# A change to a kernel

A Trainium2 kernel in raw Bass. Each change is traced through the code before it is run; then its result is given, and at the end why.

## The inputs

From the reference program:

~~~python
D_MODEL = 1024
BATCH = 1
SEQ = 512
DEPTH = 1
D_INNER = D_MODEL
M_WIDTH = D_INNER // 2
M_HEADS = 4
M_HEAD_DIM = M_WIDTH // M_HEADS
H_WIDTH = D_INNER - M_WIDTH
H_GROUPS = 8
HYENA_ORDER = 2
N_DIR = 2
CHUNK = 128
FILTER_EMB = 33
FILTER_HIDDEN = 64
N_SIN = 3
DECAY_TARGET = 1e-2
FAST_DECAY_PCT = 0.3
SLOW_DECAY_PCT = 1.5
D_FF = 4 * D_MODEL
N_GATE = 2 * N_DIR * M_HEADS
EPS = 1e-6
OFF_MQ = 0
OFF_MK = OFF_MQ + M_WIDTH
OFF_HV = OFF_MK + M_WIDTH
OFF_HX1 = OFF_HV + H_WIDTH
OFF_HX2 = OFF_HX1 + H_WIDTH
N_CONV = OFF_HX2 + H_WIDTH
OFF_MV = N_CONV
OFF_MO = OFF_MV + M_WIDTH
OFF_GATE = OFF_MO + M_WIDTH
N_IN = OFF_GATE + N_GATE
CHUNK_2 = 64
HEAD_DIM = 64
POOL_WINDOWS = (2, 4, 8, 16)
POOL_WIDTH = D_MODEL // 4
POOL_GROUP = POOL_WIDTH // len(POOL_WINDOWS)
DSA_WIDTH = 3 * D_MODEL // 8
DSA_HEADS = DSA_WIDTH // HEAD_DIM
FOX_WIDTH = 3 * D_MODEL // 8
FOX_HEADS = FOX_WIDTH // HEAD_DIM
MIX_WIDTH = POOL_WIDTH + DSA_WIDTH + FOX_WIDTH
IDX_HEADS = 8
IDX_DIM = 32
def setup_inputs(seed=0):
    out = dict(first_inputs(seed))
    for name, value in second_inputs(seed + 1).items():
        if name != "x":
            out[name + "_2"] = value
    return out
def setup_inputs(seed=0):
    import zlib
    import numpy as np
    out = dict(_drawn_inputs(seed))
    spreads = {}
    factors = {'norm_g_2': 8.0, 'pool_scale_2': 4.036, 'fox_bf_2': 2.813, 'final_g_2': 2.805}
    for name, (base, spread) in spreads.items():
        noise = np.random.default_rng([zlib.crc32(name.encode()), seed]).standard_normal(out[name].shape)
        drawn = base * np.exp(spread * noise) if base else spread * noise
        out[name] = __import__('jax').numpy.asarray(drawn.astype(out[name].dtype))
    for name, factor in factors.items():
        out[name] = (out[name] * factor).astype(out[name].dtype)
    return out
~~~

## The kernel

This version passes the check below. Parts that the changes do not touch are left out, as marked.

~~~python
from contextlib import ExitStack
import numpy as np
import concourse.bass as bass
from concourse import mybir
F32 = mybir.dt.float32
F32R = mybir.dt.float32r
ALU = mybir.AluOpType
ACT = mybir.ActivationFunctionType
AX_X = mybir.AxisListType.X
P = 128
S = 512
NT = S // P
D = 1024
ND = D // P
# ... lines 15 to 23 left out
DFF = 4 * D
NFF = DFF // P
# ... lines 26 to 36 left out
GF = 32
# ... lines 38 to 46 left out
ROW_MLP_PRE = ROW_MIX_PRE + ND
ROW_MLSTM_W = ROW_MLP_PRE + ND
ROW_HYENA_W = ROW_MLSTM_W + MH
ROW_NORM2 = ROW_HYENA_W + MH
ROW_POOL = ROW_NORM2 + ND
N_ROWS = ROW_POOL + PW // P
def weight_groups():
    def ch(n0, cols):
        return [(("cv", n0 + j), "ch", P * j, P) for j in range(cols // P)]
    def tok(name, c0, n):
        return [((name, t), f"tok{t}", c0, n) for t in range(NT)]
    def many(name, cols, c0=0):
        return [((name, j), "ch", c0 + P * j, P) for j in range(cols // P)]
    return {
# ... lines 61 to 65 left out
        "mv": ("w_in", OFF_MV, 512, tok("mv", 0, 512)),
        "mo": ("w_in", OFF_MO, 512, tok("mo", 0, 512)),
        "out0": ("w_out", 0, 512, tok("mx00", 0, 512)),
        "out1": ("w_out", 512, 512, tok("mx01", 0, 512)),
# ... lines 70 to 72 left out
        "fg": ("w_in_2", OFF_FG, AW + AH, tok("fg", 0, AW + AH)),
        "fv": ("w_in_2", OFF_FV, AW, tok("fv", 0, AW)),
        "dq": ("w_in_2", OFF_DQ, AW, many("dq", AW)),
        "dk": ("w_in_2", OFF_DK, AW, many("dk", AW)),
        "dv": ("w_in_2", OFF_DV, AW, tok("dv", 0, AW)),
        "dg": ("w_in_2", OFF_DG, AW, tok("dg", 0, AW)),
        "pool": ("w_in_2", 0, 512, many("pv", PW) + many("pg", PW, PW)),
        "fin0": ("w_out_2", 0, 512, tok("fx0", 0, 512)),
        "fin1": ("w_out_2", 512, 512, tok("fx1", 0, 512)),
    }
GROUPS = weight_groups()
GROUP_ORDER = ["hv", "hx1", "hx2", "mq", "mk", "mv", "mo", "out0", "out1", "index", "fq", "fk", "fg", "fv",
               "dq", "dk", "dv", "pool", "dg", "fin0", "fin1"]
K_ORDER = {"out0": (4, 5, 6, 7, 0, 1, 2, 3), "fin0": (0, 1, 6, 7, 2, 5, 3, 4)}
N_BEFORE = 9
UP = 4 * N_BEFORE
DOWN = UP + NFF
PIECE = {g: 4 * n + (2 * NFF if n >= N_BEFORE else 0) for n, g in enumerate(GROUP_ORDER)}
CHANNELS = {"out0": [("yT", j) for j in range(ND)],
# ... lines 92 to 96 left out
def psum_order():
    def group(g):
        return [name for name, *_ in GROUPS[g][3]]
    def turned(lo, hi):
        return [("cvT", n) for n in range(lo, hi)]
# ... lines 102 to 116 left out
    o += begin(3) + end(2) + [("yT", j) for j in range(MH, ND)] + end(3)
    o += group("out0") + [("yT", j) for j in range(MH)] + group("out1") + norm(1)
    o += [("ff1", f) for f in range(NFF)] + [("ff2", n) for n in range(2 * NT)]
# ... lines 120 to 133 left out
    o += [("mT", 2)] + group("fin1")
# ... lines 135 to 151 left out
def constants():
# ... lines 153 to 161 left out
    lo, hi = np.log(1e-2) / 1.5, np.log(1e-2) / 0.3
    deltas = np.abs(np.linspace(lo, hi, HALF, dtype=f32))
# ... lines 164 to 180 left out
    }
def build_program(nc, a, out):
    BANK = bank_table()
    with ExitStack() as ctx:
        def sb(name, shape, dtype=F32):
            return ctx.enter_context(nc.sbuf_tensor(name, shape, dtype))
        def sem(name):
            return ctx.enter_context(nc.semaphore(name))
        raw = sb("raw_weights", [P, 2, 2048])
        wh, wl = sb("weight_high", [P, 2, 1024], F32R), sb("weight_low", [P, 2, 1024], F32R)
        xh, xl = sb("x_high", [P, ND, S], F32R), sb("x_low", [P, ND, S], F32R)
        x = sb("x", [P, NT, D])
        masks = sb("masks", [P, 4, P])
        ident, cut_after, causal, chunk_bias = (masks[:, n, :] for n in range(4))
        colv = sb("colv", [P, N_ROWS])
        fcol = sb("fcol", [FHID, 6])
        row_bc = sb("row_bc", [P, D])
        rows_c = sb("rows_c", [ND2, S + ND2 + 2])
        chunk_reset = rows_c[:, 0:S]
        ident8 = rows_c[:, S:S + ND2]
        is_f, is_b = rows_c[:, S + ND2:S + ND2 + 1], rows_c[:, S + ND2 + 1:]
        gbias = sb("gbias", [ND2, 2])
        fbias = sb("fbias", [AH, 1])
        ones8 = sb("ones8", [ND2, P])
        one_col = sb("one_col", [P, 1])
        minus_half = sb("minus_half", [P, NT * HG])
        sumsq = sb("sumsq", [P, 6, 2, NT])
        rstd = sb("rstd", [P, 6, NT])
        sumsq_h, rstd_h = sb("sumsq_h", [P, NT * HG]), sb("rstd_h", [P, NT * HG])
        sumsq_m, rstd_m = sb("sumsq_m", [P, MH, NT]), sb("rstd_m", [P, MH, NT])
        gcol = sb("gcol", [P, 4, NT, ND2])
        decay = sb("decay", [P, ND2, NT])
        m_start = sb("m_start", [ND2, NT + 1])
        dec8 = sb("dec8", [ND2, NT])
        dblk = sb("dblk", [ND2, ND2, NT])
        den = sb("den", [P, 2, NT])
        gate_w = sb("gate_w", [P, ND, 16])
        gate_wh, gate_wl = sb("gate_high", [P, ND, GF + ND2], F32R), sb("gate_low", [P, ND, GF + ND2], F32R)
        iw = sb("iw", [P, NT, IH])
        fgate_tok = sb("fgate_tok", [P, NT, AH])
        top8 = sb("top8", [P, 8])
        smax = sb("smax", [P, 3, NT])
# ... lines 223 to 229 stand in the diff
            n = int(np.prod(shape))
            o = int(round(kb * 256))
            assert o + n <= main_kb * 256, (kb, shape)
            v = main[0:parts, o:o + n]
            if len(shape) == 2:
                v = v.rearrange("p (a b) -> p a b", b=shape[1])
            if len(shape) == 3:
                v = v.rearrange("p (a b c) -> p a b c", b=shape[1], c=shape[2])
            return v
        spec = [[at(16 * q + 8 * c, NT, S) for c in range(2)] for q in range(2)]
        dft_out = at(32, 2, NF, S)
        dft_in = at(40, 2, NT, S // 2)
        tap_sum = [at(48, NT, S), at(64, NT, S)]
        tap_dif = [at(56, NT, S), at(72, NT, S)]
        sig = [at(48, NT, S), at(56, NT, S), at(64, NT, S)]
        r_e, r_lf = (at(72 + 2 * n, S, parts=ND2) for n in range(2))
        wave_tmp = [at(76 + 2 * n, S) for n in range(2)]
        conv_buf = [at(80 + 2 * n, S) for n in range(8)]
        conv = {n: conv_buf[n % 8 if n >= 8 else (n + 4) % 8] for n in range(NCT)}
        proj = x[:, 0:2, :].rearrange("p a b -> p (a b)").rearrange("p (n c) -> p n c", n=4)
        kT, qT = at(80, MH, S), at(88, MH, S)
        r_den, r_in, r_w, r_m = (at(96 + 2 * n, S, parts=ND2) for n in range(4))
        wave = [at(96 + 2 * n, S) for n in range(2)]
        wave_minus = [[at(kb + 2 * n, S) for n in range(2)] for kb in (100, 108)]
        filt_w4, window, window_b = at(0, 2 * S * 2, parts=FHID), at(16, NT, S), at(24, S)
        hidden = at(26, S, parts=FHID)
        taps_b = [at(28 + 2 * n, S) for n in range(2)]
        sin_arg, sin_turn = at(48, S, parts=FHID), at(50, S, parts=FHID)
        zT = at(52, S, parts=EMB)
        filt_w = [at(54, FHID, parts=EMB), at(54.25, FHID, parts=FHID), at(54.5, FHID, parts=FHID)]
        colrows, frows = at(55, P, parts=N_ROWS), at(55.5, FHID, parts=6)
        xn_first = at(80, NT, D)
        turned = [at(96 + 2 * n, S) for n in range(4)]
        v1 = at(0, NT, MH * (P + 1)).rearrange("p t (h c) -> p t h c", h=MH)
        ktok = [at(52 + 2 * n, NT, P) for n in range(2)]
        kw = [[[at(kb + 1.5 * d + 0.5 * c, P) for c in range(3)] for d in range(2)] for kb in (104, 48)]
        wts = [[at(kb + 2 * d, NT, P) for d in range(2)] for kb in (8.25, 32)]
        state = [[at(kb + 1.75 * d, 3, P + 1) for d in range(2)] for kb in (12.25, 36)]
        inter = [at(kb, NT, P + 1) for kb in (16, 39.5)]
        nd = [at(kb, NT, P + 1) for kb in (18.25, 41.75)]
        hm = at(24, NT, HALF)
        o_gate = x[:, 0:2, :].rearrange("p a b -> p (a b)").rearrange("p (t c) -> p t c", t=NT)
        x_rows = x[0:ND2, 2:4, :].rearrange("p a b -> p (a b)").rearrange("p (t c) -> p t c", c=S)
        r_a, r_b, r_i, r_f = (x_rows[:, n, :] for n in range(4))
        sq_h, sq_m = at(96, NT, HALF), at(72, NT, HALF)
        act = at(0, NFF, S)
# ... lines 276 to 282 stand in the diff
        rdot = [at(18 + 2 * n, S) for n in range(2)]
        qkT = {"fq": at(22, 3, S), "fk": at(28, 3, S), "dq": at(34, 3, S), "dk": at(40, 3, S)}
        vtok = {"f": at(46, NT, AW), "d": at(52, NT, AW)}
        gtok = {"f": at(58, NT, AW), "d": at(22, NT, AW)}
        otok = {"f": at(64, NT, AW), "d": at(46, NT, AW)}
        prob = [at(70 + 5 * n, 10 * P) for n in range(3)]
        probT = [at(85 + 5 * n, 10, P) for n in range(2)]
        nf_bc = [at(95 + 2 * n, S) for n in range(2)]
        f_f, f_a, f_n = (at(99 + 2 * n, S, parts=AH) for n in range(3))
        pvT, pgT = at(12, 2, S), at(16, 2, S)
        win = [at(28 + 2 * n, S) for n in range(3)] + [at(0, S)]
        inv_count = at(2, 2, S)
        pooled = [at(99 + 2 * n, S) for n in range(2)]
        def beside(*kbs):
            return [main_split[:, kb * 256:kb * 256 + 1024] for kb in kbs]
        SIDE = {PIECE["out1"]: beside(32, 36), PIECE["out1"] + 1: beside(40, 44),
# ... lines 299 to 305 stand in the diff
        raw_loaded = [sem(f"raw_loaded{n}") for n in range(2)]
        high_ready, split_ready = sem("high_ready"), sem("split_ready")
        piece_used = sem("piece_used")
        xh_ready, xl_ready = sem("xh_ready"), sem("xl_ready")
        act_high, act_split = sem("act_high"), sem("act_split")
        (ld_cols, ld_masks, ld_fcols, ld_filter, ld_filt_w4, ld_window, ld_dft, ld_rows, ld_gate, ld_fb, ld_mix_post,
         ld_mlp_post, ld_final, ld_pool, ld_count, stored) = (sem("ld_" + n) for n in (
             "cols masks fcols filter filt_w4 window dft rows gate fb mix_post mlp_post final pool count stored").split())
        dve_step, act_step, pool_step = sem("dve_step"), sem("act_step"), sem("pool_step")
        consts_set, v1_ones = sem("consts_set"), sem("v1_ones")
        ld_x = [sem(f"ld_x{t}") for t in range(NT)]
        sumsq_ready = [sem(f"sumsq_ready{s}") for s in range(6)]
        rstd_ready = [sem(f"rstd_ready{s}") for s in range(6)]
        rstd_h_ready, rstd_m_ready = sem("rstd_h_ready"), sem("rstd_m_ready")
        x_ready, xn_ready = sem("x_ready"), sem("xn_ready")
        sin_arg_ready, hidden_ready, taps_ready = (sem(n) for n in "sin_arg_ready hidden_ready taps_ready".split())
        conv_ready, q_ready, k_silu, k_ready = (sem(n) for n in "conv_ready q_ready k_silu k_ready".split())
        wave_used, minus_ready, mirror_ready, spec_ready, skip_ready, long_ready = (
            sem(n) for n in "wave_used minus_ready mirror_ready spec_ready skip_ready long_ready".split())
        gate_w_ready, gate_abs, softplus_ready, exp_args, exps_ready, rows_ready, dblk_ready = (
            sem(n) for n in "gate_w_ready gate_abs softplus_ready exp_args exps_ready rows_ready dblk_ready".split())
        kw_ready, first_state, p_ready, h_ready = (sem(n) for n in "kw_ready first_state p_ready h_ready".split())
        sq_h_ready, gsum_h_ready, yn_h_ready = (sem(n) for n in "sq_h_ready gsum_h_ready yn_h_ready".split())
        gated, sumsq_m_ready, yn_m_ready = sem("gated"), sem("sumsq_m_ready"), sem("yn_m_ready")
        act_ready = sem("act_ready")
        rdot_used = sem("rdot_used")
        sel_ready = sem("sel_ready")
        fgate_abs, fsoft_ready, nf_ready = sem("fgate_abs"), sem("fsoft_ready"), sem("nf_ready")
        smax_ready, prob_ready, og_ready = (sem(n) for n in "smax_ready prob_ready og_ready".split())
        win_ready, pool_w_ready = sem("win_ready"), sem("pool_w_ready")
        out_ready = sem("out_ready")
        def full(eng, name):
            b, k = BANK[name]
            eng.wait_ge(bank_full[b], k + 1)
            return ps[b]
        def free(ins, name):
            return ins.then_inc(bank_free[BANK[name][0]], 1)
        def taken(eng, name):
            b, k = BANK[name]
            eng.wait_ge(bank_free[b], k + 1)
        CONV = {n: (n - 8) % NCT + 1 for n in range(NCT)}
        def counts(n):
            if PIECE["out1"] <= n < DOWN or n >= PIECE["fin1"]:
                return False
            return n < DOWN + NFF - 4 if DOWN <= n < DOWN + NFF else n % 4 < 3
        counted = np.cumsum([counts(n) for n in range(4 * len(GROUP_ORDER) + 2 * NFF)]).tolist()
        def used(eng, n):
            if counts(n):
                eng.wait_ge(piece_used, counted[n])
            elif UP <= n < DOWN:
                full(eng, ("ff1", n - UP))
            elif DOWN <= n < DOWN + NFF:
                full(eng, ("ff2", 2 * NT - 1))
            else:
                g = [g for g in GROUP_ORDER if PIECE[g] <= n < PIECE[g] + 4][0]
                full(eng, GROUPS[g][3][-1][0])
        def place_free(eng, n):
            before = [m for m in range(n % 2, n, 2) if m not in SIDE]
            if n not in SIDE and before:
                used(eng, before[-1])
        def piece_shape(n):
            split = SIDE[n] if n in SIDE else [w[:, n % 2, :] for w in (wh, wl)]
            if UP <= n < DOWN + NFF:
                return raw[:, n // 2 % 2, n % 2 * D:(n % 2 + 1) * D], split
            cols = [GROUPS[g][2] for g in GROUP_ORDER if PIECE[g] <= n < PIECE[g] + 4][0]
            return (raw[:, n // 2 % 2, 0:4 * cols].rearrange("p (k c) -> p k c", k=4)[:, n % 2 * 2:n % 2 * 2 + 2, :],
                    [w[:, 0:2 * cols].rearrange("p (k c) -> p k c", k=2) for w in split])
        def low_part(eng, n):
            src, (hi, lo) = piece_shape(n)
            eng.wait_ge(high_ready, n + 1)
            eng.tensor_tensor(lo, src, hi.bitcast(F32), ALU.subtract).then_inc(split_ready, 1)
# ... lines 377 to 399 left out
        def _(sp):
# ... lines 401 to 405 left out
            def weights(g):
# ... lines 407 to 409 left out
                ks = K_ORDER.get(g, range(ND))
                for half in range(2):
                    u = PIECE[g] // 2 + half
# ... lines 413 to 464 left out
            with sp.Fori(0, NFF // 4) as i:
                for j in range(2):
                    sp.wait_ge(split_ready, 4 * i + (UP + 2 * j - 2))
                    for c in range(2):
                        sp.dma_start(raw[:, j, c * D:(c + 1) * D].rearrange("p (k n) -> p k n", k=ND),
                                     w_up[:, :, bass.ds(i * 512 + (2 * j + c) * P, P)]).then_inc(raw_loaded[j], 16)
            w_down = a["w_mlp_out"].rearrange("(f p) n -> f p n", p=P)
            for f in range(0, NFF, 2):
                u = (DOWN + f) // 2
# ... lines 474 to 496 left out
        def _(pe):
# ... lines 498 to 508 left out
            def product(o, left, right, start, stop):
                (lh, ll), (rh, rl) = left, right
                pe.matmul(o, lh, rh, start=start, stop=False)
                pe.matmul(o, lh, rl, start=False, stop=False)
                return pe.matmul(o, ll, rh, start=False, stop=stop)
            def project(g, pieces=range(4)):
                ks = K_ORDER.get(g, range(ND))
                for i in pieces:
                    n = PIECE[g] + i
                    pe.wait_ge(split_ready, n + 1)
                    w = piece_shape(n)[1]
                    for name, kind, c0, cols in GROUPS[g][3]:
# ... lines 521 to 523 left out
                        for kk in range(2):
                            k = ks[2 * i + kk]
                            part = [v[:, kk, c0:c0 + cols] for v in w]
                            if kind == "ch":
                                o, left, right = bank[0:cols, :], part, (xh[:, k, :], xl[:, k, :])
                            else:
                                tok = slice(int(kind[3:]) * P, (int(kind[3:]) + 1) * P)
                                o, left, right = bank[:, 0:cols], (xh[:, k, tok], xl[:, k, tok]), part
                            mm = product(o, left, right, i + kk == 0, i == 3 and kk == 1)
# ... lines 533 to 536 left out
            def project_by_tile(g, between):
# ... lines 538 to 540 left out
                for t, name in enumerate(names):
                    tok = slice(t * P, (t + 1) * P)
                    for i in range(4):
                        n = PIECE[g] + i
                        pe.wait_ge(split_ready, n + 1)
                        w = piece_shape(n)[1]
                        for kk in range(2):
                            k = 2 * i + kk
                            mm = product(ps[BANK[name][0]][:, :], (xh[:, k, tok], xl[:, k, tok]), [v[:, kk, :] for v in w],
                                         k == 0, k == ND - 1)
# ... lines 551 to 562 left out
            def project_index(i, cols, tokens):
                g = "index"
                n = PIECE[g] + i
                pe.wait_ge(split_ready, n + 1)
                w = piece_shape(n)[1]
                for name, kind, c0, width in GROUPS[g][3]:
# ... lines 569 to 571 left out
                    for kk in range(2):
                        k = 2 * i + kk
                        part = [v[:, kk, c0:c0 + width] for v in w]
                        mm = product(bank[0:width, cols], part, (xh[:, k, cols], xl[:, k, cols]), k == 0, k == ND - 1)
# ... lines 576 to 618 left out
            for k in range(ND):
                mm = product(o[0:GF + ND2, :], (gate_wh[:, k, :], gate_wl[:, k, :]), (xh[:, k, :], xl[:, k, :]),
                             k == 0, k == ND - 1)
# ... lines 622 to 646 left out
            def turn_conv(lo):
                for n in range(lo, lo + 4):
# ... lines 649 to 765 left out
            head_begin(3)
            head_end(2)
            for j in range(MH, ND):
                turn_out(j)
            head_end(3)
            project_part("out0", 0)
            turn_out(0)
            turn_out(1)
            project_part("out0", 1)
            turn_out(2)
            project_part("out0", 2)
            turn_out(3)
            project_part("out0", 3)
            project_by_tile("out1", lambda t: turn_earlier(1, t))
            first = [BANK[("ff1", f)] for f in range(8)]
            def up_part(j, cols):
                b = first[j % 8][0]
                w = [v.rearrange("p (k n) -> p k n", k=ND) for v in piece_shape(UP + j)[1]]
                for k in range(ND):
                    mm = product(ps[b][:, cols], [v[:, k, :] for v in w], (xh[:, k, cols], xl[:, k, cols]), k == 0, k == ND - 1)
                return mm
            def project_up(j, cols, tokens):
                b, k = first[j]
                pe.wait_ge(split_ready, UP + j + 1)
                pe.wait_ge(bank_free[b], k)
                mm = up_part(j, cols)
                if tokens[0]:
                    mm.then_inc(bank_full[b], 1)
            project_renewed(1, project_up)
            at_tile[0] += NFF
            for j in range(4, 8):
                b, k = first[j]
                pe.wait_ge(split_ready, UP + j + 1)
                pe.wait_ge(bank_free[b], k)
                up_part(j, slice(0, S)).then_inc(bank_full[b], 1)
            with pe.Fori(1, NFF // 8) as i:
                for j in range(8):
                    b, k = first[j]
                    pe.wait_ge(split_ready, 8 * i + (UP + j + 1))
                    pe.wait_ge(bank_free[b], k + i)
                    up_part(8 + j, slice(0, S)).then_inc(bank_full[b], 1)
            down = [tile(("ff2", n)) for n in range(2 * NT)]
            def down_part(f, n):
# ... lines 809 to 815 stand in the diff
                pe.wait_ge(act_split, f + 1)
                if f < NFF - 4:
                    for n in range(2 * NT):
                        mm = down_part(f, n)
                    mm.then_inc(piece_used, 1)
            for n in range(2 * NT):
                for f in range(NFF - 4, NFF):
                    mm = down_part(f, n)
                made(mm, ("ff2", n))
                if n % 2 == 0:
                    turn_earlier(2, n // 2)
            project_renewed(2, project_index)
            project("fq")
            for n in (("iq", 0), ("iq", 1), ("ik", 0)):
                taken(pe, n)
            o = tile(("iw", 0))
            own = slice(ID, ID + IH)
            for t in range(NT):
                mm = pe.transpose(o[:, t * IH:(t + 1) * IH], iw_T[:, t * P:(t + 1) * P], ident[own, own])
            made(mm, ("iw", 0))
            for i, g in enumerate(("fk", "fg", None), 1):
                for h in range(IH):
                    o = tile(("ix", i, h))
                    r = ID * (h % 4)
                    made(pe.matmul(o[:, 0:(i + 1) * P], iqT[r:r + ID, h // 4, i * P:(i + 1) * P],
                                   ikT[r:r + ID, 0:(i + 1) * P], start=True, stop=True), ("ix", i, h))
                if g:
                    project(g)
            o = tile(("ff", 0))
            for t in range(NT):
                taken(pe, ("fg", t))
                mm = pe.transpose(o[0:AH, t * P:(t + 1) * P], fgate_tok[:, t, :], ident)
            made(mm, ("ff", 0))
            project("fv")
            def scores(kind, h):
                if kind == "f":
                    pe.wait_ge(nf_ready, 1)
                    made(pe.matmul(tile(("nF", h))[:, :], ident8[0:AH, h:h + 1].broadcast_to([AH, P]), f_n, start=True, stop=True), ("nF", h))
                if h % 2 == 0:
                    taken(pe, (kind + "q", h // 2))
                    taken(pe, (kind + "k", h // 2))
                r = HD * (h % 2)
# ... lines 858 to 916 left out
            project_by_tile("fin1", lambda t: None)
            assert at_tile[0] == len(order)
        @block.scalar
        def _(ac):
            done = stepper(ac, act_step)
            done_squares = []
            def square(s, half, t, source):
# ... lines 924 to 926 left out
                ac.activation(junk[s][:, m % 4, :], source, ACT.Square, scale=D ** -0.5, accum_out=sumsq[:, s, half, t:t + 1])\
# ... lines 928 to 934 left out
            def normed(s, t):
                _, n, xn = NORMS[s]
                ac.wait_ge(rstd_ready[n], t + 1)
                ac.activation(xn[:, t, :], x[:, t, :], ACT.Copy, scale=rstd[:, n, t:t + 1]).then_inc(xn_ready, 1)
            def take_norm(s, t):
                for half in range(2):
# ... lines 941 to 943 left out
                    ac.activation(xh[:, 4 * half:4 * half + 4, t * P:(t + 1) * P], v, ACT.Copy).then_inc(xh_ready, 1)
            def high(n):
                src, (hi, _) = piece_shape(n)
                ac.wait_ge(raw_loaded[n // 2 % 2], 32 * (n // 4 + 1))
                place_free(ac, n)
                ac.activation(hi, src, ACT.Copy).then_inc(high_ready, 1)
            def highs(g, *pieces):
                for i in pieces:
                    high(PIECE[g] + i)
            def renew(s, product, after):
                def square_first(t):
                    if s == 2:
                        square(2 * s - 1, 0, t, full(ac, product(t, 0))[:, :])
                square_first(0)
                for t in range(NT):
                    square(2 * s - 1, 1, t, full(ac, product(t, 1))[:, :])
# ... lines 960 to 967 left out
                high(after)
                take_norm(s, NT - 2)
                high(after + 1)
# ... lines 971 to 974 left out
            def conv_bias(n):
# ... lines 976 to 986 left out
                free(ac.activation(proj[:, n % 4, :], o, ACT.Copy), name)
            def take_turned(n):
# ... lines 989 to 991 left out
                free(ac.activation(sig[q][:, :, j * P:(j + 1) * P],
                                   full(ac, name)[:, :].rearrange("p (t c) -> p t c", t=NT), ACT.Copy), name)
# ... lines 994 to 1011 left out
            def take_even(o, name):
                free(ac.activation(o, full(ac, name)[:, :], ACT.Copy), name)
# ... lines 1014 to 1060 left out
            def take_keys(h):
# ... lines 1062 to 1066 left out
                free(ac.activation(ktok[h % 2], full(ac, name)[:, :].rearrange("p (c d) -> p c d", c=NT), ACT.Copy), name)
            def head_begin(h):
                taken(ac, ("gcol",))
                for d in range(2):
# ... lines 1071 to 1081 left out
                    ac.activation(state[h % 2][d][:, 0, :], o[:, 0:P + 1], ACT.Copy).then_inc(first_state, 1)
# ... lines 1083 to 1087 left out
            def head_end(h):
                for d in range(2):
# ... lines 1090 to 1094 left out
                    for c in range(1, NT):
                        n = c if d == 0 else NT - 1 - c
                        i = ac.activation(inter[h % 2][:, n, :], o[:, (c - 1) * (P + 1):c * (P + 1)], ACT.Copy,
                                          scale=gcol[:, 2, n, d * MH + h:d * MH + h + 1])
                    free(i, name)
            def take_out(j):
                name = ("yT", j)
                row = ROW_MLSTM_W + j if j < MH else ROW_HYENA_W + j - MH
                ac.activation(xh[:, j, :], full(ac, name)[:, :], ACT.Copy, scale=scol(row)).then_inc(xh_ready, 1)
# ... lines 1104 to 1107 left out
            for t in range(NT):
                name = ("mv", t)
                free(ac.activation(v1[:, t, :, 0:P], full(ac, name)[:, :].rearrange("p (h c) -> p h c", h=MH), ACT.Copy), name)
            head_begin(0)
            take_spectrum(1)
            take_keys(1)
            highs("mo", 2, 3)
            highs("out0", 0, 1)
            ac.wait_ge(xn_ready, NT)
            for t in range(NT):
                name = ("mo", t)
                free(ac.activation(o_gate[:, t, :], full(ac, name)[:, :], ACT.Sigmoid), name)
            head_begin(1)
            take_keys(2)
            head_end(0)
            head_begin(2)
            take_keys(3)
            head_end(1)
            square_head(0)
            head_begin(3)
            head_end(2)
            square_head(1)
            for j in range(MH, ND):
                take_out(j)
            head_end(3)
            square_head(2)
            square_head(3)
            take_out(0)
            take_out(1)
            highs("out0", 2)
            highs("out0", 3)
            take_out(2)
            take_out(3)
            highs("out1", 0, 1)
            for t in range(NT):
                square(1, 0, t, full(ac, ("mx00", t))[:, :])
            highs("out1", 2, 3)
            high(UP)
            high(UP + 1)
            renew(1, lambda t, half: ("mx01", t), UP + 2)
            first = [BANK[("ff1", f)] for f in range(8)]
            def relu_up(i, j):
                b, k = first[j]
                ac.wait_ge(bank_full[b], i + (k + 1))
                ac.wait_ge(act_ready, 8 * i + (j + 1))
                ac.activation(relu[j % 4], ps[b][:, :], ACT.Relu).then_inc(bank_free[b], 1)
            for j in range(8):
# ... lines 1155 to 1161 stand in the diff
                    ac.wait_ge(raw_loaded[(j + 2) // 2 % 2], 64 * i + 32 * ((UP + j + 2) // 4 + 1))
# ... lines 1163 to 1178 stand in the diff
                    high(DOWN + f + 2)
            ac.wait_ge(act_split, 24)
            highs("index", 0, 1, 2, 3)
            renew(2, lambda t, half: ("ff2", 2 * t + half), PIECE["fq"])
            for j in range(2):
                name = ("iq", j)
                free(ac.activation(iqT[:, j, :], full(ac, name)[:, :], ACT.Copy), name)
            name = ("ik", 0)
            o = full(ac, name)
            for r in range(4):
                ac.activation(ikT[r * ID:(r + 1) * ID, :], o[0:ID, :], ACT.Copy)
            free(ac.activation(iw_T, o[ID:ID + IH, :], ACT.Copy, scale=IH ** -0.5), name)
            def relus(i):
                for h in range(IH):
                    n = (i - 1) * IH + h
                    name = ("ix", i, h)
                    o = full(ac, name)
                    if n >= 2:
                        ac.wait_ge(rdot_used, n - 1)
                    free(ac.activation(rdot[n % 2][:, 0:(i + 1) * P], o[:, 0:(i + 1) * P], ACT.Relu), name)
            def take(g):
                for name, kind, _, _ in GROUPS[g][3]:
                    o = full(ac, name)
                    what, j = name
                    if what in ("fq", "dq"):
                        i = ac.activation(qkT[what][:, j, :], o[:, :], ACT.Copy, scale=HD ** -0.5)
                    elif what in ("fk", "dk"):
                        i = ac.activation(qkT[what][:, j, :], o[:, :], ACT.Copy)
                    elif what in ("fv", "dv"):
                        i = ac.activation(vtok[what[0]][:, j, :], o[:, 0:AW], ACT.Copy)
                    elif what in ("fg", "dg"):
                        i = ac.activation(gtok[what[0]][:, j, :], o[:, 0:AW], ACT.Silu)
                        if what == "fg":
                            i = ac.activation(fgate_tok[:, j, :], o[:, AW:AW + AH], ACT.Copy)
                    elif what == "pv":
                        ac.wait_ge(sel_ready, NT - 1)
                        i = ac.activation(pvT[:, j, :], o[:, :], ACT.Copy)
                    elif what == "pg":
                        i = ac.activation(pgT[:, j, :], o[:, :], ACT.Silu)
                    else:
                        continue
                    free(i, name)
# ... lines 1221 to 1238 left out
            def forget_rows(n, h):
# ... lines 1240 to 1242 left out
                free(ac.activation(nf_bc[n % 2], full(ac, name)[:, :], ACT.Copy), name)
# ... lines 1244 to 1252 left out
            def take_probs(n, kind, h):
                at0 = 0
                for i in range(NT):
# ... lines 1256 to 1260 left out
                    free(ac.activation(probT[n % 2][:, at0:at0 + i + 1, :],
                                       o[:, 0:(i + 1) * P].rearrange("p (s c) -> p s c", s=i + 1), ACT.Copy), name)
# ... lines 1263 to 1274 left out
            for j in range(PW // P):
                taken(ac, ("mix_pool", j))
                ac.activation(xh[:, j, :], pooled[j], ACT.Copy).then_inc(xh_ready, 1)
            def take_heads(j):
                ac.activation(xh[:, 2 + j, :], full(ac, ("mT", j))[:, :], ACT.Copy).then_inc(xh_ready, 1)
# ... lines 1280 to 1286 left out
            highs("fin1", 0, 1, 2, 3)
# ... lines 1288 to 1292 left out
        def _(ve):
# ... lines 1294 to 1304 left out
            def split_norm(s, t):
                for half in range(2):
# ... lines 1307 to 1310 left out
                    ve.tensor_tensor(xl[at_x], v, xh[at_x].bitcast(F32), ALU.subtract).then_inc(xl_ready, 1)
            def lows(g, *pieces):
                for i in pieces:
                    low_part(ve, PIECE[g] + i)
            def split_out(j):
# ... lines 1316 to 1319 left out
                free(ve.scalar_tensor_tensor(out=xl[:, j, :], in0=o[:, :], scalar=scol(row), in1=xh[:, j, :].bitcast(F32),
                                             op0=ALU.mult, op1=ALU.subtract), name)
            def sine_arg(n):
# ... lines 1323 to 1327 left out
                done(ve.tensor_scalar(sin_turn, sin_turn, MAGIC, None, ALU.subtract))
# ... lines 1329 to 1355 left out
            def short_conv(lo):
                for n in range(lo, lo + 4):
# ... lines 1358 to 1376 left out
            def add_odd(even, odd, plus, minus, sign):
# ... lines 1378 to 1380 left out
                done(ve.tensor_tensor(minus, a, b, ALU.subtract))
# ... lines 1382 to 1386 left out
            def products(q, f):
                n = NF * q + f
                up, sp = wave
                for c, (plus, minus) in enumerate(zip(wave, wave_minus[f])):
# ... lines 1391 to 1394 left out
                    ve.tensor_tensor(minus, a, b, ALU.subtract).then_inc(minus_ready, 1)
# ... lines 1396 to 1408 left out
                done(ve.tensor_tensor(k0, k0, wave_tmp[0], ALU.subtract))
            def combine(q, f):
# ... lines 1411 to 1413 left out
                for a, b in ((k1, k1m), (k0, k0m)):
                    done(ve.tensor_tensor(b, a, b, ALU.subtract))
                for a, b in ((k1, k1m), (k0, k0m)):
                    i = ve.scalar_tensor_tensor(out=a, in0=a, scalar=2.0, in1=b, op0=ALU.mult, op1=ALU.subtract)
# ... lines 1418 to 1445 left out
            done(ve.tensor_tensor(r_lf, r_lf, r_a, ALU.subtract))
            done(ve.tensor_tensor_scan(r_b, chunk_reset, r_lf, 0.0, ALU.mult, ALU.add))
            done(ve.tensor_tensor(r_e, r_e, r_b, ALU.subtract))
# ... lines 1449 to 1459 left out
            ve.tensor_tensor(chunks(r_in), m_start[:, 0:NT].rearrange("k (c o) -> k c o", o=1).broadcast_to([ND2, NT, P]),
                             chunks(r_m), ALU.subtract)
            ve.tensor_tensor(chunks(r_w), chunks(r_e), m_last.broadcast_to([ND2, NT, P]), ALU.subtract)
            ve.tensor_tensor(dec8[:, :].rearrange("k (c o) -> k c o", o=1),
                             m_start[:, 0:NT].rearrange("k (c o) -> k c o", o=1), m_last, ALU.subtract).then_inc(exp_args, 1)
# ... lines 1465 to 1583 left out
            for j in range(MH, ND):
# ... lines 1585 to 1595 left out
            def weigh(s, t, half, name, count):
                cols = slice(half * 512, (half + 1) * 512)
                ve.wait_ge(sumsq_ready[2 * s - 1], count)
                free(ve.tensor_tensor(mixed[:, t, cols], full(ve, name)[:, :], row_bc[:, cols], ALU.mult), name)
            def add(s, t):
                for _, name, _ in products_of(s, t):
                    taken(ve, name)
                ve.wait_ge(rstd_ready[2 * s - 1], t + 1)
                ve.wait_ge(ld_x[t], 32)
                for half in range(2):
                    cols = slice(half * 512, (half + 1) * 512)
                    ve.scalar_tensor_tensor(out=x[:, t, cols], in0=mixed[:, t, cols], scalar=rstd[:, 2 * s - 1, t:t + 1],
                                            in1=x[:, t, cols], op0=ALU.mult, op1=ALU.add).then_inc(x_ready, 1)
            def renew(s, after):
                def weigh_first(t):
                    if s == 2:
                        weigh(s, t, *products_of(s, t)[0])
                weigh_first(0)
                for t in range(NT):
                    weigh(s, t, *products_of(s, t)[1])
                    add(s, t)
                    if t >= 2:
                        split_norm(s, t - 2)
                    if t + 1 < NT:
                        weigh_first(t + 1)
                    if t >= 1:
                        take_norm(s, t - 1)
                low_part(ve, after)
                split_norm(s, NT - 2)
                take_norm(s, NT - 1)
                low_part(ve, after + 1)
                split_norm(s, NT - 1)
            def products_of(s, t):
                if s == 1:
                    return [(half, (f"mx0{half}", t), NT * half + t + 1) for half in range(2)]
                return [(half, ("ff2", 2 * t + half), 2 * t + half + 1) for half in range(2)]
            ve.wait_ge(ld_mix_post, 16)
            for t in range(NT):
                weigh(1, t, *products_of(1, t)[0])
            lows("out1", 2, 3)
            low_part(ve, UP)
            low_part(ve, UP + 1)
# ... lines 1638 to 1656 stand in the diff
            ve.wait_ge(ld_mlp_post, 16)
            renew(2, PIECE["fq"])
            name = ("iw", 0)
            free(ve.tensor_copy(iw[:, :, :].rearrange("p t h -> p (t h)"), full(ve, name)[:, 0:NT * IH]), name)
            taken(ve, name)
            n = 0
            for i in range(1, NT):
                w = (i + 1) * P
                sc = score[:, i - 1, 0:w]
                for h in range(IH):
                    n += 1
                    taken(ve, ("ix", i, h))
                    r = rdot[(n - 1) % 2][:, 0:w]
                    if h == 0:
                        ins = ve.tensor_scalar(sc, r, iw[:, i, h:h + 1], None, ALU.mult)
                    else:
                        ins = ve.scalar_tensor_tensor(out=sc, in0=r, scalar=iw[:, i, h:h + 1], in1=sc, op0=ALU.mult, op1=ALU.add)
                    ins.then_inc(rdot_used, 1)
                    ve.wait_ge(rdot_used, n)
                done(ve.memset(score[0:HD, i - 1, w - HD:w], LOWEST))
            def choose(lo, hi):
                rounds = TOPK // 8
                for m in range(lo, hi):
                    i, n = 1 + m // rounds, m % rounds
                    w = (i + 1) * P
                    sc, wk = score[:, i - 1, 0:w], work[:, i - 1, 0:w]
                    src = sc if n == 0 else wk
                    done(ve.max(top8[:, :], src))
                    done(ve.match_replace(wk, top8[:, :], src, TAKEN))
                    if n == rounds - 1:
                        done(ve.tensor_tensor(sc, wk, sc, ALU.is_equal))
                        ve.tensor_scalar(sc, sc, NEG, None, ALU.mult).then_inc(sel_ready, 1)
            name = ("ff", 0)
            free(ve.tensor_scalar(f_f, full(ve, name)[0:AH, :], fbias[:, :], None, ALU.add), name)
            taken(ve, name)
            ve.scalar_tensor_tensor(out=f_a, in0=f_f, scalar=-1.0, in1=f_f, op0=ALU.mult, op1=ALU.max).then_inc(fgate_abs, 1)
            done(ve.tensor_scalar(f_f, f_f, 0.0, None, ALU.min))
            ve.wait_ge(fsoft_ready, 1)
            done(ve.tensor_tensor(f_f, f_a, f_f, ALU.subtract))
            ve.tensor_tensor_scan(f_n, one_col[0:AH, :].broadcast_to([AH, S]), f_f, 0.0, ALU.mult, ALU.add).then_inc(nf_ready, 1)
            def maxima(n, kind, h):
                at0 = 0
# ... lines 1699 to 1739 left out
            for j in range(PW // P):
                ve.wait_ge(xh_ready, XH["mix_pool", j])
                ve.tensor_tensor(xl[:, j, :], pooled[j], xh[:, j, :].bitcast(F32), ALU.subtract).then_inc(xl_ready, 1)
            def split_heads(j):
# ... lines 1744 to 1746 left out
                free(ve.tensor_tensor(xl[:, 2 + j, :], o[:, :], xh[:, 2 + j, :].bitcast(F32), ALU.subtract), name)
# ... lines 1748 to 1750 left out
            ve.wait_ge(split_ready, PIECE["fin0"] + 2)
# ... lines 1752 to 1755 left out
            lows("fin1", 0, 1, 2, 3)
# ... lines 1757 to 1767 left out
        def _(po):
# ... lines 1769 to 1790 left out
            for kind in range(2):
                src = gate_w[:, :, :].rearrange("p k (d j c) -> p k d j c", d=2, j=2)[:, :, :, kind, :]
                hi, lo = (w[:, :, GF * kind:GF * kind + ND2].rearrange("p k (d c) -> p k d c", d=2) for w in (gate_wh, gate_wl))
                done(po.tensor_copy(hi, src))
                po.tensor_tensor(lo, src, hi.bitcast(F32), ALU.subtract).then_inc(gate_w_ready, 1)
            n = 0
            for q in range(2):
                for t in range(NT):
# ... lines 1799 to 1801 left out
                    po.tensor_tensor(tap_dif[q][:, t, :], b, f, ALU.subtract)
                    po.tensor_tensor(f, f, b, ALU.add).then_inc(taps_ready, 1)
                    n += 1
            def mirror(q, f):
# ... lines 1806 to 1818 left out
                po.tensor_tensor(k0, k0, wave_tmp[1], ALU.subtract).then_inc(mirror_ready, 1)
# ... lines 1820 to 1874 left out
            with po.Fori(0, NFF // 8) as i:
# ... lines 1876 to 1882 left out
            def lows(g, *pieces):
                for i in pieces:
                    low_part(po, PIECE[g] + i)
            po.wait_ge(split_ready, PIECE["fq"] + 2)
# ... lines 1887 to 1901 left out
            for j in range(2):
# ... lines 1903 to 1911 left out
                po.tensor_tensor(w, w, v, ALU.subtract).then_inc(win_ready, 1)
# ... lines 1913 to 1931 left out
~~~

## The check

Each version is built for the chip and then run in the instruction-level simulator with its race detector on. The run must end, and the outputs must be finite and agree with the reference within bounds. A version can fail by a data race, a semaphore race, a deadlock, NaN or inf, wrong values, a read of memory that it has not written, or a refusal by the build. The simulator fills memory that was never written with NaN and refuses most reads of bytes that still belong to an earlier tile.

## Change 1, to the kernel above

~~~diff
--- before.py
+++ after.py
@@ -223,7 +223,7 @@
         ssum = sb("ssum", [P, 3, NT])
         pool_w = sb("pool_w", [P, 2, P])
         main_kb = 112
-        with nc.sbuf_tensor("main_split", [P, int(main_kb * 256)], F32R) as main_split:
+        with nc.sbuf_tensor("main_split", [P, 108 * 256], F32R) as main_split:
             pass
         main = sb("main", [P, int(main_kb * 256)])
         def at(kb, *shape, parts=P):
@@ -276,7 +276,7 @@
         xn_mlp = at(0, NT, D)
         mixed = at(80, NT, D)
         relu = [at(96 + 2 * n, S) for n in range(4)]
-        junk = [at(kb, 4, 512) for kb in (56, 48, 48, 64, 64, 64)]
+        junk = [at(kb, 4, 512) for kb in (56, 48, 48, 64, 64, 72)]
         iqT, ikT = at(0, 2, S), at(4, S)
         iw_T = at(48, S)[ID:ID + IH, :]
         score, work = at(6, 3, S), at(12, 3, S)
@@ -299,7 +299,11 @@
                 UP: beside(64, 68), UP + 1: beside(72, 76),
                 DOWN + NFF - 4: beside(0, 4), DOWN + NFF - 3: beside(8, 12),
                 **{PIECE["index"] + i: beside(16 + 8 * i, 20 + 8 * i) for i in range(4)},
-                PIECE["fin1"]: beside(95, 104), PIECE["fin1"] + 1: beside(108, 58)}
+                PIECE["fin1"]: beside(95, 104), PIECE["fin1"] + 1: beside(58, 64)}
+        AHEAD = 4
+        act_ahead = [[main_split[:, kb * 256:kb * 256 + S] for kb in (80 + 4 * f, 82 + 4 * f)] for f in range(AHEAD)]
+        def act_parts(f):
+            return act_ahead[f] if f < AHEAD else [v[:, (f - AHEAD) % ND, :] for v in (xh, xl)]
         ps = [ctx.enter_context(nc.psum_tensor(f"bank{n}", [P, 512], F32)) for n in range(8)]
         bank_full = [sem(f"bank_full{n}") for n in range(8)]
         bank_free = [sem(f"bank_free{n}") for n in range(8)]
@@ -809,7 +813,7 @@
                 t, half = n // 2, n % 2
                 w = piece_shape(DOWN + f)[1]
                 tok = slice(t * P, (t + 1) * P)
-                return product(down[n][:, :], (xh[:, f % 8, tok], xl[:, f % 8, tok]), [v[:, half * 512:(half + 1) * 512] for v in w],
+                return product(down[n][:, :], [v[:, tok] for v in act_parts(f)], [v[:, half * 512:(half + 1) * 512] for v in w],
                                f == 0, f == NFF - 1)
             for f in range(NFF):
                 pe.wait_ge(split_ready, DOWN + f + 1)
@@ -1155,7 +1159,7 @@
                 relu_up(0, j)
                 if j >= 2:
                     high(UP + j + 2)
-            with ac.Fori(1, NFF // 8) as i:
+            with ac.Fori(1, NFF // 8 - 1) as i:
                 for j in range(8):
                     relu_up(i, j)
                     src, (hi, _) = piece_shape(UP + j + 2 + 8)
@@ -1163,16 +1167,19 @@
                     ac.activation(hi, src, ACT.Copy).then_inc(high_ready, 1)
             def act_part(f):
                 ac.wait_ge(act_ready, 4 + f + 1)
-                if f < 8:
+                if AHEAD <= f < AHEAD + ND:
                     full(ac, ("ff1", NFF - 1))
-                else:
-                    used(ac, DOWN + f - 8)
-                ac.activation(xh[:, f % 8, :], act[:, f, :], ACT.Copy).then_inc(act_high, 1)
-            for f in range(4):
-                act_part(f)
+                elif f >= AHEAD:
+                    used(ac, DOWN + f - ND)
+                ac.activation(act_parts(f)[0], act[:, f, :], ACT.Copy).then_inc(act_high, 1)
+            for j in range(8):
+                relu_up(NFF // 8 - 1, j)
+                high(DOWN - 8 + j + 2)
+                if j >= 8 - AHEAD:
+                    act_part(j - 8 + AHEAD)
             for f in range(NFF):
-                if f + 4 < NFF:
-                    act_part(f + 4)
+                if f + AHEAD < NFF:
+                    act_part(f + AHEAD)
                 if f + 2 < NFF:
                     if f + 2 == NFF - 4:
                         ac.wait_ge(act_split, 8)
@@ -1638,19 +1645,22 @@
             renew(1, UP + 2)
             for j in range(2, 8):
                 low_part(ve, UP + j + 2)
-            with ve.Fori(1, NFF // 8) as i:
+            with ve.Fori(1, NFF // 8 - 1) as i:
                 for j in range(8):
                     src, (hi, lo) = piece_shape(UP + j + 2 + 8)
                     ve.wait_ge(high_ready, 8 * i + (UP + j + 3))
                     ve.tensor_tensor(lo, src, hi.bitcast(F32), ALU.subtract).then_inc(split_ready, 1)
             def act_part(f):
+                hi, lo = act_parts(f)
                 ve.wait_ge(act_high, f + 1)
-                ve.tensor_tensor(xl[:, f % 8, :], act[:, f, :], xh[:, f % 8, :].bitcast(F32), ALU.subtract).then_inc(act_split, 1)
-            for f in range(4):
-                act_part(f)
+                ve.tensor_tensor(lo, act[:, f, :], hi.bitcast(F32), ALU.subtract).then_inc(act_split, 1)
+            for j in range(8):
+                low_part(ve, DOWN - 8 + j + 2)
+                if j >= 8 - AHEAD:
+                    act_part(j - 8 + AHEAD)
             for f in range(NFF):
-                if f + 4 < NFF:
-                    act_part(f + 4)
+                if f + AHEAD < NFF:
+                    act_part(f + AHEAD)
                 if f + 2 < NFF:
                     low_part(ve, DOWN + f + 2)
             lows("index", 0, 1, 2, 3)
~~~

### Trace

1. The diff, in order.
 - `main_split` narrows from 112*256 to 108*256 columns, while `main` keeps 112.
 - `junk[5]` moves from kb 64 to kb 72.
 - `SIDE[PIECE["fin1"]+1]` goes from (108, 58) to (58, 64).
 - New `AHEAD`, `act_ahead` (kb 80 to 96) and `act_parts`.
 - `down_part` takes its left operand from `act_parts(f)`.
 - The ACT and DVE `Fori` loops end one trip earlier. Their last trip, eight `j` steps, is unrolled with `act_part(0..3)` mixed in, and the slot and wait of `act_part` change.

2. Is every `main_split` slice inside 108 kb? The largest `beside` start is 104, and 104*256+1024 = 108*256, exactly the end. `act_ahead[3]` is 92 and 94, each 512 columns, so it ends at 96. `wave_minus` at 108 to 112 uses `main`, still 112 kb wide. `main_split` is released before `main` is allocated, so both should start at the same address. That holds for an allocator that places from the low end; allocator direction is not printed, which leaves a small residue.

3. Operand forms. `act_ahead[f]` holds two [128, 512] F32R views, and `v[:, tok]` gives [128, 128]. For f >= 4, `v[:, (f - AHEAD) % ND, :]` is also two-dimensional. ACT and DVE write these through F32R names, and DVE reads `hi.bitcast(F32)`. All are SBUF operands, legal as stationary input. The weights stay [128, 512], one bank of output.

4. Do the unrolled steps handle the same pieces? NFF = 32, so the old loop ran i = 1, 2, 3 and the new one runs 1, 2. Trip i = 2, j = 7 handles UP+2+7+16 = UP+25. The unrolled j = 0 handles DOWN-8+2 = UP+26, and j = 7 handles DOWN+1. Nothing is skipped or repeated.
 - The old raw wait was 64i + 32*((UP+j+2)//4+1). At i = 3 it equals 32*(n//4+1) for n = UP+j+26, which `high` issues.
 - The DVE wait was 8i+UP+j+3 = UP+27+j, and `low_part` waits n+1 = UP+27+j. Equal.

5. What does `place_free` wait for? For n = UP+26+j, the last earlier piece of the same parity outside `SIDE` is UP+24+j. `used` becomes `full(("ff1", 24+j))`, which `relu_up(3, j)` has just met. For DOWN+1 it is ff1 31. The slot is free before ACT writes, and DVE follows through `high_ready`.

6. Can the mixed order deadlock? Take j = 4. ACT does relu 28, high UP+30, then `act_part(0)`, waiting `act_ready` 5. `relu_up(3, 4)` already waited 8*3+5 = 29, so that is met. DVE does low UP+30, then waits `act_high` 1, which that copy gives. ACT next needs ff1 29, whose piece UP+29 was split at j = 3. At j = 6 ff1 30 needs UP+30, split before DVE's `act_part(0)`. At j = 7 ff1 31 needs UP+31, split at j = 5, before `act_part(1)`, whose high ACT has issued. Each wait points backwards. No cycle.

7. Who owns kb 80 to 96 when `act_part(0)` writes it? `mixed` is read by DVE in `add(1, t)`. DVE then produces `xl` in `split_norm`, PE consumes those for ff1, and ACT has waited on ff1 banks before the write. The Trainium skill says VectorE is strict FIFO, and the later `xl_ready` increments come from completed work; `x_ready` increments sit on the adds themselves. `relu` starts at 96 and the UP side pieces end at 80. No overlap on either side.

8. Is it overwritten too early? The next writer is `weigh(2, 0, ...)` after `full(("ff2", 0))`. That matmul is later in PE order than all reads of f = 0 to 3, and the skill's tensor engine page states that matmuls complete in program order. Closed.

9. Ring of `xh`/`xl`. f = 4 to 11 take slots 0 to 7 after `full(("ff1", 31))`, the last reader of the normalised input. f = 12 takes slot 0, held by f = 4, and waits `used(DOWN+4)`, a counted piece. A middle trip, f = 20, waits DOWN+12. The last, f = 31, takes slot 3 held by f = 23 and waits DOWN+23, under the counted limit of 28. At the time of `act_part(f+4)` the awaited piece is DOWN+f-4, whose weight and activation were issued long before. DVE writes the low half only after `act_high` f+1, so it inherits the order.

10. The last four parts now sit in slots 0 to 3 rather than 4 to 7. Does `take_norm(2, t)` hit them? It writes all eight slots, but only token columns t, after both ff2 halves of t are full; PE then reads only later columns. The slot number does not matter.

11. Side pieces over `act`: `act_split` 8 covers kb 0 to 16 and 24 covers kb 16 to 48. `act_split` still counts f in order, so the thresholds hold.

12. fin1 piece 1: high at 58 to 62 lies in `gtok["f"]` (58 to 64), and low at 64 to 68 lies in `otok["f"]` (64 to 70). Readers of the first end before the last fox transpose, and the second is read by the fox transposes. `fin0` needs every mT, and the order ends `("mT", 2)` then fin1. ACT issues `highs("fin1", ...)` after the `take_heads` region; the exact calls are left out. With all heads taken, both regions are dead, and DVE's low write follows `high_ready`.

13. `junk[5]` at 72 to 80 overlaps `prob` 0 and 1 (70 to 80) and 72 to 75 of nothing in fin1. Its squares follow full fx banks, after PE's reads of `prob`. The old place would have met the low piece at 64; the new one avoids it. `mixed` starts at 80.

14. The riskiest new access is the write to kb 80 to 96 during the last ff1 trips; it is closed by the ff1 `bank_full` waits behind `add(1, t)` and, at the other end, by `full(("ff2", 0))`. Residues are the unprinted head order before fin1 and the narrower alias tensor. The forecast is a pass.

Verdict before the run: it passes the check (chance of passing: 86 in 100).

### Result

The version passed the check.

## Why change 1 passed

A near version failed with a data race:

~~~text
RaceCondition: Single-core race (core 0)
WRITE(main) without proper synchronization with prior op READ(main_split) which is PE instruction #4374, but this WRITE is only synchronized with PE instructions through #4342.
Prior Instruction I-5230 :  PE Matmult out=[dt.float32@bank0_set:[[512, 128], [1, 512]]] in=[dt.float32r@main_split_set+16384:[[27648, 128], [1, 512]], dt.float32r@x_high_set+1152:[[4096, 128], [1, 128]]] start_tensor_calc=False stop_tensor_calc=False tile_size=(128, 128) tile_position=(0, 0) 
[cut]
~~~

From that version to this one:

~~~diff
--- before.py
+++ after.py
@@ -277,5 +277,5 @@
         mixed = at(80, NT, D)
         relu = [at(96 + 2 * n, S) for n in range(4)]
-        junk = [at(kb, 4, 512) for kb in (56, 48, 48, 64, 64, 64)]
+        junk = [at(kb, 4, 512) for kb in (56, 48, 48, 64, 64, 72)]
         iqT, ikT = at(0, 2, S), at(4, S)
         iw_T = at(48, S)[ID:ID + IH, :]
~~~

The tightest place is the pairing of `PIECE["fin1"] + 1: beside(58, 64)` with `junk`. The narrower `main_split` forces this piece off kb 108, and its low half now fills kb 64 to 68. `project_by_tile` walks all four pieces again for each token tile, so PE keeps reading that half until the last tile. `junk[5] = at(72, 4, 512)` spans kb 72 to 80, clear of kb 58 to 62, 64 to 68, 95 to 99 and 104 to 108.

The near version keeps 64 in that list, so `junk[5]` spans kb 64 to 72. Its message names a PE read at `main_split_set+16384`; 16384/256 = 64. `x_high_set+1152` is 2*512+128: k = 2, token tile 1, with the low weights as moving operand, so this is `fin1` piece 1. The writer's line is cut. It is likely the ACT `square` for `fx0`, whose wait covers `fin0` but none of `fin1`: the read is the eighth matmul of tile 1 at 24 matmuls a tile, and 32 back from #4374 is #4342, just before tile 0. The deciding rule comes from the message: a write must be ordered after every earlier read of its bytes by another engine. The kernel before the change had `beside(108, 58)`, which never met kb 64 to 72.

On a chip. No chip run of this version is shown, and a pass in the simulator leaves that open.

The trace in hindsight. The forecast was right. Step 13 decided it: "The old place would have met the low piece at 64; the new one avoids it", which the near run confirms. Step 12, and step 13 for the reads of `prob`, rested partly on left-out head and `fin1` lines; the clean run settles these orders for the simulator. It also settles the doubt in step 2 about `main_split` and `main` sharing a start, as far as that check goes. The counts in steps 4, 5, 9 and 10 hold on recount: UP+25 ends the loop, f = 31 takes slot 3 after f = 23, and the last four parts use slots 0 to 3.

To carry over. When a weight piece moves within an aliased buffer, compare its new byte range with every scratch tile written while that piece is still being read, including write-only outputs such as `junk`. A piece that is reread for each token tile stays live until the last tile.
